# A change to a kernel

A Trainium2 kernel in raw Bass. Each change is traced through the code before it is run; then its result is given, and at the end why.

## The inputs

From the reference program:

~~~python
D_MODEL = 2048
BATCH = 1
SEQ = 256
DEPTH = 2
CHUNK = 64
Q_BLOCK = 128
N_MEM = 256
MAX_OFFSET = 4096
H_A = 4
DK_A = 64
DV_A = 2 * DK_A
H_B = 6
D_B = 128
FORGET_BIAS_CENTRE = 2.0
H_C = 6
Q_LORA = 512
KV_LORA = 256
D_NOPE = 64
D_ROPE = 32
DV_C = 128
ROPE_THETA = 10000.0
D_MIX = H_A * DV_A + H_B * D_B + H_C * DV_C
SPLIT_SIZES = (H_A * 2 * DK_A, H_A * 2 * DK_A, H_A * DV_A,
               H_B * D_B, H_B * D_B, H_B * D_B, H_B,
               Q_LORA, KV_LORA, D_ROPE)
D_IN = 2 * H_A * 2 * DK_A + H_A * DV_A + 3 * H_B * D_B + H_B + Q_LORA + KV_LORA + D_ROPE
N_BUCKETS = 32
MAX_DISTANCE = 512
H_X = 4
D_X = 128
D_FF = 4096
CONV_W = 3
EPS = 1e-6
NEG_INF = -1e30
kernel_name = "hymba_style_diff_fox_mla_streaming_trunk"
_drawn_inputs = setup_inputs
def setup_inputs(seed: int = 0) -> dict:
    key = jax.random.key(seed)
    ks = jax.random.split(key, 22)
    f32 = jnp.float32
    def nrm(k, shape, scale):
        return jax.random.normal(k, shape, f32) * scale
    def gain(k, shape):
        return 1.0 + 0.05 * jax.random.normal(k, shape, f32)
    x = nrm(ks[0], (BATCH, SEQ, D_MODEL), 1.0)
    mem = nrm(ks[1], (BATCH, N_MEM, D_MODEL), 1.0)
    offset = jax.random.randint(ks[2], (BATCH, 1), 0, MAX_OFFSET, dtype=jnp.int32)
    positions = offset + jnp.arange(SEQ, dtype=jnp.int32)[None, :]
    rel_bias = nrm(ks[3], (N_BUCKETS, H_A), 0.5)
    w_in = nrm(ks[4], (DEPTH, D_MODEL, D_IN), D_MODEL ** -0.5)
    b_forget = FORGET_BIAS_CENTRE + 0.5 * jax.random.normal(ks[5], (DEPTH, H_B), f32)
    lam = nrm(ks[6], (DEPTH, 4, DK_A), 0.1)
    q_norm = gain(ks[7], (DEPTH, Q_LORA))
    kv_norm = gain(ks[8], (DEPTH, KV_LORA))
    w_uq = nrm(ks[9], (DEPTH, Q_LORA, H_C * (D_NOPE + D_ROPE)), Q_LORA ** -0.5)
    w_ukv = nrm(ks[10], (DEPTH, KV_LORA, H_C * (D_NOPE + DV_C)), KV_LORA ** -0.5)
    head_norm = gain(ks[11], (DEPTH, D_MIX))
    w_out = nrm(ks[12], (DEPTH, D_MIX, D_MODEL), D_MIX ** -0.5)
    norm_gains = gain(ks[13], (DEPTH, 6, D_MODEL))
    mem_norm = gain(ks[14], (DEPTH, D_MODEL))
    wq_x = nrm(ks[15], (DEPTH, D_MODEL, H_X * D_X), D_MODEL ** -0.5)
    wkv_x = nrm(ks[16], (DEPTH, D_MODEL, 2 * H_X * D_X), D_MODEL ** -0.5)
    wo_x = nrm(ks[17], (DEPTH, H_X * D_X, D_MODEL), (H_X * D_X) ** -0.5)
    w_up = nrm(ks[18], (DEPTH, D_MODEL, 2 * D_FF), D_MODEL ** -0.5)
    conv_w = nrm(ks[19], (DEPTH, CONV_W, 2 * D_FF), CONV_W ** -0.5)
    conv_b = nrm(ks[20], (DEPTH, 2 * D_FF), 0.02)
    w_down = nrm(ks[21], (DEPTH, D_FF, D_MODEL), D_FF ** -0.5)
    return {"x": x, "mem": mem, "positions": positions, "rel_bias": rel_bias,
            "w_in": w_in, "b_forget": b_forget, "lam": lam, "q_norm": q_norm,
            "kv_norm": kv_norm, "w_uq": w_uq, "w_ukv": w_ukv, "head_norm": head_norm,
            "w_out": w_out, "norm_gains": norm_gains, "mem_norm": mem_norm,
            "wq_x": wq_x, "wkv_x": wkv_x, "wo_x": wo_x, "w_up": w_up,
            "conv_w": conv_w, "conv_b": conv_b, "w_down": w_down}
def setup_inputs(seed=0):
    import zlib
    import numpy as np
    out = dict(_drawn_inputs(seed))
    spreads = {}
    factors = {'conv_b': 2.82}
    for name, (base, spread) in spreads.items():
        noise = np.random.default_rng([zlib.crc32(name.encode()), seed]).standard_normal(out[name].shape)
        drawn = base * np.exp(spread * noise) if base else spread * noise
        out[name] = jnp.asarray(drawn.astype(out[name].dtype))
    for name, factor in factors.items():
        out[name] = (out[name] * factor).astype(out[name].dtype)
    return out
~~~

## The kernel

This version passes the check below. Parts that the changes do not touch are left out, as marked.

~~~python
from contextlib import ExitStack
import numpy as np
import concourse.bass as bass
from concourse import mybir
F32 = mybir.dt.float32
F32R = mybir.dt.float32r
BF16 = mybir.dt.bfloat16
I32 = mybir.dt.int32
ALU = mybir.AluOpType
ACT = mybir.ActivationFunctionType
AX = mybir.AxisListType.X
P = 128
D, SEQ, DEPTH = 2048, 256, 2
TB = SEQ // P
KC = D // P
H_A, DK_A, H_B, D_B, H_C = 4, 64, 6, 128, 6
# ... lines 17 to 20 left out
HEADS = H_A + H_B + H_C
# ... lines 22 to 27 left out
W_IN_GROUPS = [
# ... lines 29 to 37 left out
N_IN = sum(g[2] for g in W_IN_GROUPS)
P_OUT = N_IN
P_MEMK = P_OUT + 32
P_WQ = P_MEMK + 8
# ... lines 42 to 44 left out
UPG = 16
# ... lines 46 to 64 left out
C_FSGN = C_H1 + DEPTH * KC
C_FSUB, C_FLO, C_FA, C_FONE, C_FNEG, C_FPOS = [C_FSGN + 1 + i for i in range(5)] + [C_FSGN + 6 + H_B]
NCONST = C_FPOS + H_B
# ... lines 68 to 70 left out
HEAD_SEQ = [("C", h) for h in range(H_C)] + [("B", h) for h in range(H_B)] + [("A", h) for h in range(H_A)]
# ... lines 72 to 77 left out
BATCHES = {H_A + H_B: (HEADS, H_C - 1), H_A: (H_A + H_B, H_C + H_B - 1), 0: (H_A, HEADS - 1)}
# ... lines 79 to 113 left out
def layer_steps(layer):
    after = {}
    def at(p, *steps):
        after.setdefault(p, []).extend(steps)
    ends = {}
    p = 0
    for gi, (name, _, n, _, _) in enumerate(W_IN_GROUPS):
        p += n
        ends[name] = p - 1
        at((10 if layer else 12) if name == "cq" else p - 1, ("evac", gi))
    if layer == 0:
        at(4, ("params",))
        at(5, ("tables",))
        at(7, ("x_stats", 0, 0))
# ... lines 128 to 134 stand in the diff
            at(p + 3, ("bias", i))
        for i, p in enumerate((7, 12, 14, 19)):
            at(p, ("trig", i))
    at(12 if layer else 14, ("latent", "squares_q"))
    for i, part in ((0, "squares"), (2 if layer else 3, "rstd"), (4 if layer else 5, "scale"), (5, "rope_k")):
# ... lines 140 to 142 left out
    for i, part in enumerate(("abs", "exp", "one", "ln", "log_f")):
# ... lines 144 to 171 left out
    at(o_at[-1], ("osq", HEADS - 1), ("load_gain", 0), ("onorm", 0))
    at(98, ("head_T", 6), ("head_T", 7))
    at(99, ("load_mem",))
    at(P_OUT + 13, ("evac", G_OUT))
    at(P_OUT + 15, ("evac", G_OUT + 1))
    for i in range(8):
        at(P_OUT + 18 + i, ("mem_T", i))
    if layer == 0:
        at(P_OUT + 2, ("load_mem_rows",))
# ... lines 181 to 187 stand in the diff
    at(P_MEMK + 7, ("evac", G_MEMK + 1))
    for i in range(8):
        at(P_MEMK + i // 2, ("upd", 0, i))
        at(P_MEMK + 3 + i // 2, ("h2", i))
# ... lines 192 to 198 stand in the diff
        at(P_MEMV + (0 if h < 2 else 1), ("XS", h))
        at(P_MEMV + 1 + h, ("XN", h))
        at(P_MEMV + 3 + h, ("XT", h))
# ... lines 202 to 206 left out
    for p in range(P_UP - 2):
        if layer > 0 and p < 8:
            continue
        if layer > 0 and p == 8:
            steps += LAYER_TURN
        steps.append(("mm", p))
        steps.extend(sorted(after.get(p, []), key=lambda s: s[0] != "evac"))
# ... lines 214 to 230 left out
    _, kind, _, ch, w = W_IN_GROUPS[gi]
# ... lines 232 to 236 left out
    for layer in range(DEPTH):
# ... lines 238 to 248 left out
GROUP = {g[0]: i for i, g in enumerate(W_IN_GROUPS)}
# ... lines 250 to 269 left out
        self.eng, self.sem, self.n = eng, sem, 0
    def done(self, ins):
        ins.then_inc(self.sem, 1)
        self.n += 1
        self.eng.wait_ge(self.sem, self.n)
def build(nc, stream, x_in, x_t_in, mem_in, mem_t_in, pos_in, consts_in, cols_in, rows_in, lam_in, gains_in, out):
    with ExitStack() as ctx:
        def sem(name):
            return ctx.enter_context(nc.semaphore(name))
        base = (nc.sbuf_base + 31) // 32 * 32
        K = 1024
        def sb(name, shape, off, dt=F32):
            n = int(np.prod(shape[1:])) * (2 if dt == BF16 else 4)
            assert base + off + n <= nc.sbuf_usable_end, (name, off, n)
            return nc.alloc_sbuf_tensor_at(name, shape, dt, offset=base + off)
# ... lines 285 to 291 left out
        BIG = 112 * K
        qa_t = sb("qa_t", [P, 4, SEQ], BIG)
        ka_t = sb("ka_t", [P, 4, SEQ], BIG + 4 * K)
        qb_t = sb("qb_t", [P, 6, SEQ], BIG + 8 * K)
        kb_t = sb("kb_t", [P, 6, SEQ], BIG + 14 * K)
# ... lines 297 to 302 left out
        o_t = sb("o_t", [P, HEADS, 2, SEQ], BIG, F32R)
# ... lines 304 to 306 left out
        k_cat = sb("k_cat", [P, TB, H_C, DQ_C], BIG + 12 * K + 768)
        rope_a = sb("rope_a", [P, TB, H_C, HR], BIG + 17 * K + 512)
        rope_b = sb("rope_b", [P, TB, H_C, HR], BIG + 18 * K + 256)
        rope_c = sb("rope_c", [P, TB, H_C, HR], BIG + 19 * K)
# ... lines 311 to 318 stand in the diff
        past_edge = sb("past_edge", [P, SEQ], BIG + 24 * K)
        dtab = sb("dtab", [P, 3, H_A], BIG + 25 * K)
        dpart = sb("dpart", [P, 3, H_A], BIG + 25 * K + 64, BF16)
# ... lines 322 to 335 left out
        act_t = sb("act_t", [P, 2 * KC, 2, SEQ], BIG, F32R)
        gain_f = sb("gain_f", [P, D], 176 * K)
        y_f = sb("y_f", [P, 8, TB, 256], 96 * K)
# ... lines 339 to 346 stand in the diff
        rm_t = sb("rm_t", [P, SEQ], SCR + 12 * K)
        junk_o = sb("junk_o", [P, TB, P], SCR + 15 * K)
        up_lo = sb("up_lo", [P, 4, SEQ], SCR)
        up_u = sb("up_u", [P, 4, SEQ], SCR + 4 * K)
        up_c = sb("up_c", [P, 4, SEQ], SCR + 8 * K)
        up_g = sb("up_g", [P, 2, SEQ], SCR + 12 * K)
        up_a = sb("up_a", [P, 2, SEQ], SCR + 14 * K)
# ... lines 354 to 359 left out
        mask_b = small("mask_b", [P, 384])
        mask_c = small("mask_c", [P, 384])
        ident = small("ident", [P, P])
        r_t = small("r_t", [P, SEQ])
        cols = small("cols", [P, NCOL])
        rows = small("rows", [P, NROW])
        consts = small("consts", [P, NCONST])
# ... lines 367 to 378 left out
        rst_x = small("rst_x", [P, TB])
        rst_m = small("rst_m", [P, TB])
# ... lines 381 to 394 left out
        z_f = small("z_f", [P, TB, H_B])
        e_f = small("e_f", [P, TB, H_B])
        z_w = small("z_w", [P, TB, 4, 32])
# ... lines 398 to 417 left out
        rstx_ready = sem("rstx_ready")
        rstm_ready = sem("rstm_ready")
# ... lines 420 to 458 left out
        f_abs = sem("f_abs")
        f_exp = sem("f_exp")
# ... lines 461 to 467 stand in the diff
        osq_ready = sem("osq_ready")
        on_ready = sem("on_ready")
        xm_ready = sem("xm_ready")
        xpn_ready = sem("xpn_ready")
        up_free = [sem(f"up_free{i}") for i in range(2)]
# ... lines 473 to 491 left out
        def acc_read(l, g):
            return acc_free[acc_slot(l, g)], (l * NGROUPS + g) // 2 + 2
        def item_read(l, item):
            w = ITEM[(l, item)]
            return bank_free[w % 4], w // 4 + 2
        def item_done(l, item):
            return bank_done, ITEM[(l, item)] + 1
# ... lines 499 to 516 left out
        def tsplit_job(item, layer):
            kind, i = item
            two = [2 * i, 2 * i + 1]
            if kind in ("h1", "h1_0", "h1_1"):
                at = C_H1 + layer * KC
                return h_t, two, [consts[:, at + c:at + c + 1] for c in two]
            if kind == "h2":
# ... lines 524 to 529 left out
                heads = HEAD_ORDER[2 * i:2 * i + 2]
                return o_t, heads, [cols[:, CHEAD + h:CHEAD + h + 1] for h in heads]
            if kind == "latent_T":
# ... lines 533 to 538 stand in the diff
        def _(sp):
            sp.dma_start(raw[:, 0, :], stream[0]).then_inc(landed[0], 16)
            sp.dma_start(x_t[:, 0:2, :], x_t_in[:, 0:2, :]).then_inc(x_t_here[0], 16)
# ... lines 542 to 577 left out
        def _(pe):
            pe.sem_inc(split_free, SPL)
# ... lines 580 to 592 left out
            for l in range(DEPTH):
# ... lines 594 to 604 left out
                def nat_mm(g, slot, c0, src, chunks, width, first, last, col=0, woff=0, tbs=range(TB)):
                    hi = w_hi[:, slot, woff:woff + len(chunks) * width].rearrange("p (c n) -> p c n", n=width)
                    lo = w_lo[:, slot, woff:woff + len(chunks) * width].rearrange("p (c n) -> p c n", n=width)
                    for j, c in enumerate(chunks):
                        f, e = first and j == 0, last and j == len(chunks) - 1
                        for tb in tbs:
                            dst = acc(l, g, tb)[:, col:col + width]
# ... lines 612 to 629 left out
                def tile_ready(item):
                    pe.wait_ge(*item_read(l, item))
# ... lines 632 to 663 left out
                                tile_ready(("h1", j))
# ... lines 665 to 713 left out
                def piece(p):
# ... lines 715 to 723 left out
                    elif p < P_MEMV:
                        k, j = (p - P_MEMK) // 4, (p - P_MEMK) % 4
                        src, tiles = (m_t, "mem_T") if k < 2 else (h2_t, "h2")
# ... lines 727 to 754 left out
                    else:
                        j = p - P_UP
                        if j == 0:
                            pe.wait_ge(*acc_read(l, G_WO + 2))
                            pe.wait_ge(up_free[0], l * (UPG // 2) + 1)
# ... lines 760 to 783 left out
                def x_tile(step):
# ... lines 785 to 789 left out
                    else:
                        pe.wait_ge(*x_block(l, {"h2": 0, "h3": 1}[kind], i))
                    x_transposes(take_bank(step), i)
                for step in LAYER_STEPS[l]:
# ... lines 794 to 831 left out
                    elif kind == "bias":
# ... lines 833 to 836 left out
                        for part in range(3):
                            for s in range(4):
                                mm = pe.matmul(b[32 * s:32 * s + 32, :], tab_bd[:, part, :], ind[:, i % 2, 512 * s:512 * s + 512],
# ... lines 840 to 853 stand in the diff
                        h = step[1]
                        pe.wait_ge(*acc_read(l, G_MEMK + h // 2))
                        pe.wait_ge(*acc_read(l, G_WQ + h // 2))
# ... lines 857 to 870 left out
                    elif kind == "XO":
# ... lines 872 to 874 left out
                        for h in range(H_X):
                            pe.wait_ge(*item_read(l, ("XT", h)))
# ... lines 877 to 879 left out
                        pe.wait_ge(*acc_read(l, G_MEMV))
# ... lines 881 to 884 left out
                    elif kind == "latent_T":
                        pe.wait_ge(c_scaled, l + 1)
                        b = take_bank(step)
                        for kk, c in enumerate(LATENT_CHUNKS[step[1]]):
                            src = cq[:, :, c * P:(c + 1) * P] if c < 4 else ckv[:, :, (c - 4) * P:(c - 3) * P]
# ... lines 890 to 892 left out
                    elif kind == "latent_qk_T":
# ... lines 894 to 896 left out
                        for a, src in enumerate((q_nat, k_cat)):
                            for tb in range(TB):
                                mm = pe.transpose(b[0:DQ_C, a * SEQ + tb * P:a * SEQ + (tb + 1) * P], src[:, tb, h, :], ident[:])
                        mm.then_inc(bank_done, 1)
                    elif kind == "forget_scan":
                        pe.wait_ge(lf_ready, l + 1)
                        b = take_bank(step)
                        for tb in range(TB):
                            mm = pe.transpose(b[:, tb * P:(tb + 1) * P], z_w[:, tb].rearrange("p g h -> p (g h)"), ident[:])
                        mm.then_inc(bank_done, 1)
                    elif kind == "S":
                        hk, h = HEAD_SEQ[step[1]]
                        if hk == "A":
                            pe.wait_ge(*acc_read(l, GROUP[f"qa{h // 2}"]))
                            pe.wait_ge(*acc_read(l, GROUP[f"ka{h // 2}"]))
# ... lines 912 to 918 stand in the diff
                            b = take_bank(("S", job))
                            m = job[1]
                            for tb, (o, nk) in enumerate(((0, P), (P, SEQ))):
                                dst, q = b[:, o:o + nk], slice(tb * P, (tb + 1) * P)
                                if hk == "A":
# ... lines 924 to 931 stand in the diff
                    elif kind == "T":
                        n = step[1]
                        slot = score_tile_slot(n)
# ... lines 935 to 939 left out
                        for t, o in enumerate((0, P, 2 * P)):
                            mm = pe.transpose(b[:, t * P:(t + 1) * P], s_sb[:, slot, o:o + P], ident[:])
                        mm.then_inc(bank_done, 1)
                    elif kind == "O":
                        n = step[1]
                        hk, h = HEAD_SEQ[n]
                        v = {"A": va, "B": vb, "C": vc}[hk]
                        for name in {"A": ["va"], "B": ["vb", "vbf"], "C": ["ukv0", "ukv1", "ukv2"]}[hk]:
                            pe.wait_ge(*acc_read(l, GROUP[name]))
                        pe.wait_ge(*item_read(l, ("T", n)))
# ... lines 950 to 968 left out
                for b in range(4):
                    if b != r_bank:
                        pe.wait_ge(*item_read(*LAST_ITEMS[(l, b)]))
                pe.wait_ge(up_free[1], l * (UPG // 2) + 1)
                for j in range(8):
                    up_piece(1, j, P_UP + 8 + j, last_bank=r_bank if j == 0 else None)
                pe.sem_inc(gate, 1)
                with pe.Fori(0, UPG // 2 - 1) as i:
                    for half in (0, 1):
                        pe.wait_ge(up_free[half], l * (UPG // 2) + i + 2)
                        for j in range(8):
                            up_piece(half, j, i * 16 + (P_UP + 16 + 8 * half + j))
                pe.wait_ge(up_free[0], l * (UPG // 2) + UPG // 2 + 1)
                for k in range(4):
                    g = G_DOWN + k
                    take_acc(g)
                    for j in range(16 if k < 3 else 14 if l < DEPTH - 1 else LAST_BY_TILE):
                        take_piece(P_DOWN + 16 * k + j)
                        if k == 0:
                            pe.wait_ge(act_ready, l * UPG + j + 1)
                        nat_mm(g, j % SPL, 0, act_t, [2 * j, 2 * j + 1], 512, j == 0, j == 15).then_inc(split_free, 1)
                pe.wait_ge(up_free[1], l * (UPG // 2) + UPG // 2 + 1)
# ... lines 991 to 995 left out
        def _(act):
            def split_hi(slot, rslot, landed_count, piece_count, width=PW):
                act.wait_ge(landed[rslot], landed_count)
                act.wait_ge(split_free, piece_count)
                act.activation(w_hi[:, slot, 0:width], raw[:, rslot, 0:width], ACT.Copy).then_inc(hi_ready, 1)
            act.dma_start(consts[:], consts_in).then_inc(first_here, 16)
# ... lines 1002 to 1013 left out
            def x_t_chunk(c):
                act.wait_ge(x_t_here[c // 2 if c < 4 else c // 4 + 1], 16)
                act.activation(h_t[:, c, 0, :], x_t[:, c, :], ACT.Copy, scale=tsplit_job(("h1", c // 2), 0)[2][c % 2]).then_inc(x_t_hi, 1)
            for p in range(SPL):
# ... lines 1018 to 1022 left out
                act.activation(w_hi[:, p, 0:512], raw[:, p, 0:512], ACT.Copy).then_inc(half_hi, 1)
                if p < 2:
                    x_t_chunk(2 * p)
                act.activation(w_hi[:, p, 512:1024], raw[:, p, 512:1024], ACT.Copy).then_inc(hi_ready, 1)
# ... lines 1027 to 1032 left out
            for l in range(DEPTH):
# ... lines 1034 to 1040 left out
                def read_bank(item):
                    act.wait_ge(*item_done(l, item))
                    return bank(l, item)
                def free_bank(ins, item):
                    ins.then_inc(bank_free[ITEM[(l, item)] % 4], 1)
# ... lines 1046 to 1103 left out
                for step in LAYER_STEPS[l]:
# ... lines 1105 to 1118 left out
                    elif kind == "evac":
# ... lines 1120 to 1126 left out
                        if gi == G_MEMV:
                            act.wait_ge(rstm_ready, 1)
                            act.wait_ge(memv_first, l + 1)
                            act.activation(vx[:, 0, :], acc(l, gi, 0), ACT.Copy, scale=rst_m[:, 0:1]).then_inc(vx_first, 1)
                            group_done(gi)
                            act.activation(vx[:, 1, :], acc(l, gi, 1), ACT.Copy, scale=rst_m[:, 1:2]).then_inc(acc_free[acc_slot(l, gi)], 1)
# ... lines 1133 to 1142 left out
                        if scaled:
                            act.wait_ge(rstx_ready, l * 3 + 1)
# ... lines 1145 to 1170 left out
                    elif kind == "bias":
                        i = step[1]
                        b = read_bank(step)
                        dst = bias_raw0[:, i, :] if i < 2 else bias_raw1[:, i - 2, :]
                        act.activation(dst, b, ACT.Copy).then_inc(bias_out, 1)
                        act.wait_ge(bias_out, i + 1)
                        act.sem_inc(bank_free[ITEM[(l, step)] % 4], 1)
                    elif kind == "y_scale":
                        tb = step[1]
                        act.wait_ge(root_ready, 2 * l + tb + 1)
                        for i in POOLED:
                            act.activation(y_a[:, i, tb, :], y_a[:, i, tb, :], ACT.Copy, scale=rst[:, tb:tb + 1]).then_inc(y_scaled, 1)
# ... lines 1183 to 1185 left out
                    elif step == ("latent", "squares_q"):
                        act.wait_ge(*acc_read(l, GROUP["cq"]))
# ... lines 1188 to 1191 left out
                    elif step == ("latent", "squares"):
                        act.wait_ge(*acc_read(l, GROUP["ckv"]))
# ... lines 1194 to 1197 left out
                    elif step == ("latent", "scale"):
                        act.wait_ge(rst_ready, l + 1)
                        for tb in range(TB):
                            act.activation(cq[:, tb, :], cq[:, tb, :], ACT.Copy, scale=rst[:, tb:tb + 1])
                        for tb in range(TB):
                            ins = act.activation(ckv[:, tb, 0:256], ckv[:, tb, 0:256], ACT.Copy, scale=rst[:, 2 + tb:3 + tb])
# ... lines 1204 to 1207 left out
                        x_stats(*step[1:])
                    elif kind == "lam":
                        act.wait_ge(lam_prod_ready, l + 1)
# ... lines 1211 to 1217 stand in the diff
                        col = {"A": 0, "B": H_A, "C": H_A + H_B}[hk] + h
                        act.wait_ge(*item_read(l, ("O", n)))
                        if n > 0:
                            act.wait_ge(osq_ready, l * HEADS + n)
# ... lines 1222 to 1225 left out
                    elif kind == "root_table":
                        act.activation(lamv[:, 5:6], ident[:, 0:1], ACT.Sqrt)
                    elif kind == "load_gain":
                        if step[1] == 0:
                            act.wait_ge(*item_done(l, ("O", HEADS - 1)))
                        else:
                            act.wait_ge(*acc_read(l, G_OUT + 3))
                        act.dma_start(gain_a[:], gains_in[l * 3 + step[1]].partition_broadcast(P)).then_inc(gain_here, 16)
                    elif kind == "load_mem":
                        act.wait_ge(*item_done(l, ("head_T", 7)))
                        act.dma_start(m_x[:], mem_t_in).then_inc(mem_x_here, 16)
                    elif kind == "load_mem_rows":
                        act.wait_ge(*pieces_used(l, P_OUT))
                        act.dma_start(m_nat[:], mem_in.rearrange("(t p) d -> p t d", p=P)).then_inc(mem_here, 16)
                    elif kind == "mem_T":
                        i = step[1]
                        act.wait_ge(*pieces_used(l, P_OUT))
                        act.wait_ge(mem_sq, 2)
                        act.wait_ge(mem_x_here, l * 16 + 16)
                        dst, chunks, gains = tsplit_job(step, l)
# ... lines 1246 to 1274 left out
                    elif step == ("forget", "exp"):
                        act.wait_ge(f_abs, l + 1)
                        act.activation(e_f[:], e_f[:], ACT.Exp, scale=-1.0).then_inc(f_exp, 1)
                    elif step == ("forget", "ln"):
                        act.wait_ge(f_one, l + 1)
                        act.activation(e_f[:], e_f[:], ACT.Ln).then_inc(f_ln, 1)
# ... lines 1281 to 1288 left out
                    elif kind == "T":
                        n = step[1]
                        b = read_bank(step)
                        if n >= 1:
                            act.wait_ge(*item_done(l, ("O", n - 1)))
# ... lines 1294 to 1296 left out
                def up_tail(i, half, j):
                    g = i * 2 + half
                    if j == 0:
                        act.wait_ge(*pieces_used(l, i * 16 + (P_UP + 8 * half + 8)))
                        act.wait_ge(up_free[1 - half], l * (UPG // 2) + i + (1 + half))
                        act.activation(up_lo[:], ps[:, 4 * half:4 * half + 4, SEQ:2 * SEQ], ACT.Copy).then_inc(up_lo_ready, 1)
                    if j == 3:
                        act.wait_ge(up_conv_ready, l * UPG + g + 1)
                        act.activation(up_g[:], up_c[:, 0:2, :], ACT.Gelu_apprx_tanh).then_inc(up_gelu_ready, 1)
                    if j == 5:
                        act.wait_ge(up_mul_ready, l * UPG + g + 2)
                        act.activation(act_t[:, bass.ds(2 * g, 2), 0, :], up_a[:], ACT.Copy).then_inc(up_hi_ready, 1)
# ... lines 1309 to 1335 left out
        def _(dve):
# ... lines 1337 to 1347 left out
            def lo_tile(dst, chunks, gains, b):
                for kk, c in enumerate(chunks):
                    src, hi = b[:, kk * SEQ:(kk + 1) * SEQ], dst[:, c, 0, :].bitcast(F32)
# ... lines 1351 to 1363 left out
                dve.scalar_tensor_tensor(h_t[:, c, 1, :], x_t[:, c, :], tsplit_job(("h1", c // 2), 0)[2][c % 2],
                                         h_t[:, c, 0, :].bitcast(F32), ALU.mult, ALU.subtract).then_inc(x_t_done, 1)
# ... lines 1366 to 1440 left out
            for l in range(DEPTH):
# ... lines 1442 to 1446 left out
                def read_bank(item):
                    dve.wait_ge(*item_done(l, item))
                    return bank(l, item)
                def free_bank(ins, item):
                    ins.then_inc(bank_free[ITEM[(l, item)] % 4], 1)
# ... lines 1452 to 1457 left out
                def t_evac(g, dst, factors):
                    dve.wait_ge(t_lo_ready, l * len(T_GROUPS) + T_GROUPS.index(g) + 1)
                    st.done(dve.tensor_tensor(dst, ps[:, 2 * acc_slot(l, g):2 * acc_slot(l, g) + 2, 0:SEQ], t_lo[:], ALU.add))
                    dve.tensor_tensor(dst, dst, factors[:].unsqueeze(1).to_broadcast([P, 2, SEQ]), ALU.mult).then_inc(
                        acc_free[acc_slot(l, g)], 1)
                def y_gain(g, yk, yt, gt):
# ... lines 1464 to 1476 left out
                    dve.sem_inc(acc_free[acc_slot(l, g)], 1)
# ... lines 1478 to 1480 left out
                def y_part(layer, k):
                    dve.wait_ge(*last_square(layer, k, -1))
# ... lines 1483 to 1485 left out
                    dve.sem_inc(ypart_ready, 1)
                def y_root(layer, k, tb):
                    c = slice(tb, tb + 1)
                    dve.wait_ge(*last_square(layer, k, tb))
                    dve.tensor_scalar(nvar[:, c], ysq[:, tb, 3:4], -0.5 / D, ypart[:, tb, 2:3], ALU.mult, ALU.add)
                    dve.wait_ge(ydev_ready, layer * 4 + (2 * k + tb - 1))
# ... lines 1492 to 1494 left out
                def x_part(k):
# ... lines 1496 to 1498 left out
                    dve.sem_inc(xpart_ready, 1)
                def x_root(k):
# ... lines 1501 to 1510 left out
                    dve.sem_inc(rstx_ready, 1)
                def y_last(layer, k, tb):
                    yt, gt = (y_a, gain_a) if k == 1 else (y_f, gain_f)
                    dve.wait_ge(*last_square(layer, k, tb))
                    st.done(dve.tensor_tensor(yt[:, 6:8, tb, :], acc(layer, last_group(k), tb).rearrange("p (b n) -> p b n", n=256),
                                              gt[:, 1536:2048].rearrange("p (b n) -> p b n", n=256), ALU.mult))
                def upd_tile(k, tb, i):
# ... lines 1518 to 1521 left out
                    if k == 1 and i == 0:
                        dve.sem_inc(root_ready, 1)
# ... lines 1524 to 1529 left out
                for step in LAYER_STEPS[l]:
# ... lines 1531 to 1546 left out
                    elif kind == "y_last":
                        k, tb = step[1:]
                        y_last(l if k == 1 else l - 1, k, tb)
                        if tb == 1:
                            dve.sem_inc(acc_free[acc_slot(l if k == 1 else l - 1, last_group(k))], 1)
                    elif kind == "upd_tile":
                        upd_tile(*step[1:])
                    elif kind == "evac":
                        gi = step[1]
                        if gi >= G_OUT:
                            if gi < G_MEMK:
# ... lines 1558 to 1569 stand in the diff
                                y_gain(gi, 4 + gi - G_WO, y_a, gain_a)
                            continue
# ... lines 1572 to 1578 stand in the diff
                        i = step[1]
                        tb, blk, rows_of, keys = BIAS_ROUNDS[i]
                        if i >= 2:
                            dve.wait_ge(*item_done(l, ("bias", i - 2)))
# ... lines 1583 to 1585 left out
                        at = posg[:, tb, :, rows_of * blk:rows_of * blk + rows_of].unsqueeze(3).to_broadcast(shape)
                        key = past_edge[:, 0:keys].unsqueeze(1).unsqueeze(1).to_broadcast(shape)
# ... lines 1588 to 1595 left out
                    elif step == ("trig", 2):
                        turn_rest(1, 0.0)
                        dve.sem_inc(setup_dve, 1)
                    elif step == ("latent", "rstd"):
                        dve.wait_ge(lat_sq, l + 1)
                        rsqrt(rst[:, 0:4], 0, 4, [(ssq[:, 0:2], Q_LORA, 2), (ssq[:, 2:4], KV_LORA, 2)])
                        dve.sem_inc(rst_ready, 1)
                    elif step == ("latent", "rope_k"):
                        dve.wait_ge(*acc_read(l, GROUP["ckv"]))
# ... lines 1605 to 1619 left out
                    elif kind == "x_rstd":
# ... lines 1621 to 1623 left out
                        dve.sem_inc(rstx_ready, 1)
# ... lines 1625 to 1628 left out
                    elif kind == "mem_rstd":
                        dve.wait_ge(mem_sq, 2)
                        rsqrt(rst_m[:], 8, 8 + TB, [(ssq[:, 0:TB], D, TB)])
                        dve.sem_inc(rstm_ready, 1)
                    elif kind == "y_rstd":
                        y_rstd()
                    elif kind == "upd" and step[1] == 1 and step[2] in POOLED:
                        dve.wait_ge(*x_block(l, 1, step[2] - 1))
                        dve.wait_ge(*x_pooled(l, step[2]))
                        dve.sem_inc(x_ready, 1)
                    elif kind == "upd":
                        x_update(y_f if step[1] == 2 else y_a, step[2])
                    elif kind == "lam":
                        if l > 0:
                            dve.wait_ge(*item_read(l, ("h1", 7)))
# ... lines 1644 to 1656 left out
                    elif kind == "XN":
                        h = step[1]
                        dve.wait_ge(*item_read(l, ("XS", h)))
# ... lines 1660 to 1663 left out
                    elif kind == "rope_q":
                        dve.wait_ge(*acc_read(l, GROUP["uq0"]))
                        dve.wait_ge(*acc_read(l, GROUP["uq1"]))
# ... lines 1667 to 1677 left out
                    elif kind == "k_cat":
                        dve.wait_ge(*acc_read(l, GROUP["ukv2"]))
                        for tb in range(TB):
                            ins = dve.tensor_copy(k_cat[:, tb, :, D_NOPE:], kr[:, tb:tb + 1, :].to_broadcast([P, H_C, D_ROPE]))
                        ins.then_inc(k_cat_ready, 1)
                    elif step == ("forget", "abs"):
                        dve.wait_ge(*acc_read(l, GROUP["vbf"]))
                        bf = rows[:, RBF:RBF + H_B].unsqueeze(1).to_broadcast([P, TB, H_B])
                        st.done(dve.tensor_tensor(z_f[:], z_f[:], bf, ALU.add))
                        dve.scalar_tensor_tensor(e_f[:], z_f[:], -1.0, z_f[:], ALU.mult, ALU.max).then_inc(f_abs, 1)
                    elif step == ("forget", "one"):
                        dve.wait_ge(f_exp, l + 1)
                        dve.tensor_scalar(e_f[:], e_f[:], 1.0, None, ALU.add).then_inc(f_one, 1)
                        st.done(dve.tensor_scalar(z_f[:], z_f[:], 0.0, None, ALU.min))
                    elif step == ("forget", "log_f"):
# ... lines 1693 to 1717 stand in the diff
                        scale = {"A": DK_A, "B": D_B, "C": DQ_C}[hk] ** -0.5
                        if hk == "A":
                            dve.wait_ge(bias_done, 1)
                        else:
                            dve.wait_ge(setup_pool, 2)
# ... lines 1723 to 1733 stand in the diff
                            dve.tensor_reduce(nmax[:, j % 4, 0:1], s[:, 0:P], AX, ALU.max, negate=True)
                            dve.tensor_reduce(nmax[:, j % 4, 1:2], s[:, P:384], AX, ALU.max, negate=True).then_inc(s_ready, 1)
                    elif kind == "N":
                        n = step[1]
                        hk, h = HEAD_SEQ[n]
                        jl = JOB[jobs_of(n)[-1]]
                        dve.wait_ge(p_ready, l * len(JOB) + jl + 1)
                        if hk == "A":
# ... lines 1742 to 1754 left out
                    elif kind == "O":
                        n = step[1]
                        hk, h = HEAD_SEQ[n]
# ... lines 1758 to 1761 left out
                    elif kind == "onorm":
                        h0 = step[1]
                        h1, n = BATCHES[h0]
                        nh = h1 - h0
                        dve.wait_ge(osq_ready, l * HEADS + n + 1)
# ... lines 1767 to 1778 left out
                dve.wait_ge(*item_read(l, ("R", "h3")))
                dve.sem_inc(gate, 1)
                def up_split(i, half, j):
                    split_dyn(P_UP + 8 * half + SPL, j, i, 16)
                def up_tail(i, half, j):
                    g = i * 2 + half
                    if j == 0:
                        dve.wait_ge(up_lo_ready, l * UPG + g + 1)
                        dve.tensor_tensor(up_u[:], ps[:, 4 * half:4 * half + 4, 0:SEQ], up_lo[:], ALU.add).then_inc(up_sum, 1)
                        dve.wait_ge(up_sum, l * UPG + g + 1)
                        dve.tensor_tensor(up_u[:], up_u[:], r_t[:].unsqueeze(1).to_broadcast([P, 4, SEQ]), ALU.mult).then_inc(
                            up_free[half], 1)
                    if j == 2:
                        dve.wait_ge(up_aff_ready, l * UPG + g + 1)
# ... lines 1793 to 1796 left out
                        dve.wait_ge(up_tap, l * UPG + g + 1)
# ... lines 1798 to 1801 left out
                    if j == 4:
                        dve.wait_ge(up_gelu_ready, l * UPG + g + 1)
                        dve.tensor_tensor(up_a[:], up_g[:], up_c[:, 2:4, :], ALU.mult).then_inc(up_mul_ready, 1)
                    if j == 6:
                        dve.wait_ge(up_hi_ready, l * UPG + g + 1)
                        dve.tensor_tensor(act_t[:, bass.ds(2 * g, 2), 1, :], up_a[:],
                                          act_t[:, bass.ds(2 * g, 2), 0, :].bitcast(F32), ALU.subtract).then_inc(act_ready, 1)
# ... lines 1809 to 1838 left out
        def _(pool):
            pool.memset(z_w[:], 0.0).then_inc(zeros_ready, 1)
# ... lines 1841 to 1853 left out
            pool.sem_inc(setup_pool, 1)
# ... lines 1855 to 1868 left out
            pool.wait_ge(pool_step, 7)
            pool.sem_inc(bias_done, 1)
# ... lines 1871 to 1876 stand in the diff
                        c = slice(256 * i, 256 * i + 256)
                        ins = pool.tensor_tensor(x[:, tb, c], y_a[:, i, tb, :], x[:, tb, c], ALU.add)
                        if tb == 1:
                            ins.then_inc(x_pool, 1)
                with pool.Fori(0, UPG // 2) as i:
                    for half in range(2):
                        g = i * 2 + half
                        pool.wait_ge(up_mul_ready, l * UPG + g + 1)
                        pool.tensor_copy(cw[:], cols[:, bass.ds(g * 16 + CCONV, 16)]).then_inc(cw_ready, 1)
                        pool.wait_ge(cw_ready, l * UPG + g + 1)
                        pool.wait_ge(up_free[half], l * (UPG // 2) + i + 2)
                        pool.sem_inc(gate, 1)
# ... lines 1889 to 1913 left out
        for name, kind, _, chunks, _ in W_IN_GROUPS:
# ... lines 1915 to 1940 left out
def kernel(**inputs):
# ... lines 1942 to 1947 left out
    consts = np.zeros((P, NCONST), np.float32)
# ... lines 1949 to 1978 left out
        consts[rows_g, C_EDGE] = edge
# ... lines 1980 to 2006 left out
~~~

## The check

Each version is built for the chip and then run in the instruction-level simulator with its race detector on. The run must end, and the outputs must be finite and agree with the reference within bounds. A version can fail by a data race, a semaphore race, a deadlock, NaN or inf, wrong values, a read of memory that it has not written, or a refusal by the build. The simulator fills memory that was never written with NaN and refuses most reads of bytes that still belong to an earlier tile.

## Change 1, to the kernel above

~~~diff
--- before.py
+++ after.py
@@ -128,7 +128,6 @@
         at(9, ("x_stats", 0, 1))
         at(11, ("x_rstd", 0))
     at(8 if layer else 26, ("lam",))
-    at(11 if layer else 14, ("R", "h1"))
     if layer == 0:
         for i, p in enumerate((24, 26, 28, 30, 32, 34)):
             at(p, ("ind", i))
@@ -181,7 +180,6 @@
         at(P_OUT + 16, ("mem_stats", 0))
         at(P_OUT + 17, ("mem_stats", 1))
         at(P_OUT + 20, ("mem_rstd",))
-    at(P_OUT + 22, ("R", "mem"))
     at(P_OUT + 23, ("evac", G_OUT + 2))
     at(P_OUT + 31, ("evac", G_OUT + 3), ("y_rstd", 0))
     at(P_MEMK + 3, ("evac", G_MEMK))
@@ -192,7 +190,6 @@
     at(P_MEMK + 2, ("load_gain", 1), ("x_stats", 1, 0))
     at(P_MEMK + 4, ("x_stats", 1, 1))
     at(P_MEMK + 6, ("x_rstd", 1))
-    at(P_WQ + 1, ("R", "h2"))
     at(P_WQ + 3, ("evac", G_WQ))
     at(P_WQ + 7, ("evac", G_WQ + 1))
     for h in range(H_X):
@@ -311,8 +308,6 @@
         c_t = sb("c_t", [P, 6, 2, SEQ], BIG + 48 * K, F32R)
         lf_ones = sb("lf_ones", [P, SEQ], BIG + 15 * K)
         f_row = sb("f_row", [P, SEQ], BIG + 16 * K)
-        f_hi = sb("f_hi", [P, SEQ], BIG + 26 * K, F32R)
-        f_part = sb("f_part", [P, SEQ], BIG + 27 * K)
         pos_i = sb("pos_i", [P, SEQ + TB + 2 * 32], BIG + 21 * K, I32)
         pos = sb("pos", [P, SEQ + TB + 2 * 32], BIG + 22 * K + 512)
         posk, posg = pos[:, 0:SEQ], pos[:, SEQ + TB:].rearrange("p (t s r) -> p t s r", t=TB, r=8)
@@ -339,8 +334,8 @@
         SCR = 176 * K
         s_sb = sb("s_sb", [P, 3, 384], SCR)
         p_t = sb("p_t", [P, 384], SCR + 4 * K + 512)
-        fa = sb("fa", [P, SEQ], SCR + 6 * K, F32R)
-        fb = sb("fb", [P, H_B, SEQ], SCR + 7 * K, F32R)
+        f_q = sb("f_q", [P, H_B, TB], SCR + 6 * K)
+        f_k = sb("f_k", [P, H_B, SEQ], SCR + 7 * K)
         t_lo = sb("t_lo", [P, 2, SEQ], SCR + 13 * K)
         gain_a = sb("gain_a", [P, D], SCR)
         junk = sb("junk", [P, D], SCR + 8 * K, BF16)
@@ -461,7 +456,12 @@
         f_one = sem("f_one")
         f_ln = sem("f_ln")
         lf_ready = sem("lf_ready")
-        fab_ready = sem("fab_ready")
+        f_summed = sem("f_summed")
+        f_put = sem("f_put")
+        f_got = sem("f_got")
+        r_put = sem("r_put")
+        r_got = sem("r_got")
+        rm_got = sem("rm_got")
         s_ready = sem("s_ready")
         p_ready = sem("p_ready")
         pn_ready = sem("pn_ready")
@@ -533,6 +533,8 @@
                 return c_t, LATENT_CHUNKS[i], [cols[:, CQN + c:CQN + c + 1] for c in LATENT_CHUNKS[i]]
             return xo_t, [i], None
         bias_hbm0 = nc.dram_tensor("bias_hbm0", (4 * H_A, 4, 8 * P), F32, kind="Internal").ap()
+        f_hbm = nc.dram_tensor("f_hbm", (DEPTH, H_B, SEQ), F32, kind="Internal").ap()
+        r_hbm = nc.dram_tensor("r_hbm", (2 * DEPTH + 1, SEQ), F32, kind="Internal").ap()
         bias_hbm1 = nc.dram_tensor("bias_hbm1", (4 * H_A, 4, 8 * SEQ), F32, kind="Internal").ap()
         block = ctx.enter_context(nc.Block())
         @block.sync
@@ -840,14 +842,10 @@
                                                start=(part == 0), stop=(part == 2), skip_group_check=True)
                         mm.then_inc(bank_done, 1)
                     elif kind == "R":
-                        if step[1] == "mem":
-                            pe.wait_ge(rstm_ready, 1)
-                        else:
-                            pe.wait_ge(rstx_ready, l * 3 + int(step[1][1]))
-                        src = rst_m if step[1] == "mem" else rst_x
+                        pe.wait_ge(rstx_ready, l * 3 + 3)
                         b = take_bank(step)
                         for tb in range(TB):
-                            mm = pe.matmul(b[:, tb * P:(tb + 1) * P], src[:, tb:tb + 1].to_broadcast([P, P]), ident[:],
+                            mm = pe.matmul(b[:, tb * P:(tb + 1) * P], rst_x[:, tb:tb + 1].to_broadcast([P, P]), ident[:],
                                            start=True, stop=True)
                         mm.then_inc(bank_done, 1)
                     elif kind == "XS":
@@ -912,7 +910,6 @@
                         elif hk == "B":
                             pe.wait_ge(*acc_read(l, GROUP[f"qb{h // 2}"]))
                             pe.wait_ge(*acc_read(l, GROUP[f"kb{h // 2}"]))
-                            pe.wait_ge(fab_ready, l + 1)
                         else:
                             pe.wait_ge(*item_read(l, ("latent_qk_T", h)))
                         for job in jobs_of(step[1]):
@@ -924,8 +921,7 @@
                                     r = slice(m * DK_A, (m + 1) * DK_A)
                                     mm = pe.matmul(dst, qa_t[r, h, q], ka_t[r, h, 0:nk], start=True, stop=True)
                                 elif hk == "B":
-                                    pe.matmul(dst, qb_t[:, h, q], kb_t[:, h, 0:nk], start=True, stop=False)
-                                    mm = pe.matmul(dst, fa[:, q], fb[:, h, 0:nk], start=False, stop=True)
+                                    mm = pe.matmul(dst, qb_t[:, h, q], kb_t[:, h, 0:nk], start=True, stop=True)
                                 else:
                                     mm = pe.matmul(dst, qc_t[0:DQ_C, h, q], kc_t[0:DQ_C, h, 0:nk], start=True, stop=True)
                             mm.then_inc(bank_done, 1)
@@ -1211,7 +1207,7 @@
                         act.activation(lamv[:, 2:4], lamv[:, 0:2], ACT.Exp).then_inc(lam_exp_ready, 1)
                     elif kind == "R":
                         b = read_bank(step)
-                        free_bank(act.activation((rm_t if step[1] == "mem" else r_t)[:], b[:, 0:SEQ], ACT.Copy), step)
+                        free_bank(act.activation(r_t[:], b[:, 0:SEQ], ACT.Copy), step)
                     elif kind == "osq":
                         n = step[1]
                         hk, h = HEAD_SEQ[n]
@@ -1558,12 +1554,12 @@
                                 y_gain(gi, gi - G_OUT, y_a, gain_a)
                             elif gi < G_WQ:
                                 if gi == G_MEMK:
-                                    dve.wait_ge(*item_read(l, ("R", "mem")))
+                                    dve.wait_ge(rm_got, 16 * (l + 1))
                                 k = gi - G_MEMK
                                 t_evac(gi, kx_t[:, 2 * k:2 * k + 2, :], rm_t)
                             elif gi < G_MEMV:
                                 if gi == G_WQ:
-                                    dve.wait_ge(*item_read(l, ("R", "h2")))
+                                    dve.wait_ge(r_got, 16 * (2 * l + 2))
                                 k = gi - G_WQ
                                 t_evac(gi, qx_t[:, 2 * k:2 * k + 2, :], r_t)
                             elif gi >= G_WO:
@@ -1572,7 +1568,7 @@
                         name = W_IN_GROUPS[gi][0]
                         if W_IN_GROUPS[gi][1] == "T":
                             if name == "qb0":
-                                dve.wait_ge(*item_read(l, ("R", "h1")))
+                                dve.wait_ge(r_got, 16 * (2 * l + 1))
                             t, i = {"qa": qa_t, "ka": ka_t, "qb": qb_t, "kb": kb_t}[name[:2]], int(name[2])
                             t_evac(gi, t[:, 2 * i:2 * i + 2, :], r_t)
                     elif kind == "ind":
@@ -1693,25 +1689,15 @@
                         dve.wait_ge(f_ln, l + 1)
                         wide = [P, 4, H_B]
                         for tb in range(TB):
-                            ins = dve.tensor_tensor(z_w[:, tb, :, 0:H_B], z_f[:, tb:tb + 1, :].to_broadcast(wide),
-                                                    e_f[:, tb:tb + 1, :].to_broadcast(wide), ALU.subtract)
+                            ins = dve.tensor_tensor(z_w[:, tb, :, 0:H_B], e_f[:, tb:tb + 1, :].to_broadcast(wide),
+                                                    z_f[:, tb:tb + 1, :].to_broadcast(wide), ALU.subtract)
                         ins.then_inc(lf_ready, 1)
                     elif kind == "forget_scan":
                         b = read_bank(step)
                         st.done(dve.memset(lf_ones[:], 1.0))
-                        ins = dve.tensor_tensor_scan(f_row[:], lf_ones[:], b[:, 0:SEQ], 0.0, ALU.mult, ALU.add)
-                        free_bank(ins, step)
+                        free_bank(dve.tensor_tensor_scan(f_row[:], lf_ones[:], b[:, 0:SEQ], 0.0, ALU.mult, ALU.add), step)
                         dve.wait_ge(*item_read(l, step))
-                        fc = [consts[:, c:c + 1] for c in (C_FSGN, C_FSUB, C_FLO, C_FA, C_FONE)]
-                        st.done(dve.tensor_scalar(f_row[:], f_row[:], fc[0], None, ALU.mult))
-                        st.done(dve.tensor_copy(f_hi[:], f_row[:]))
-                        st.done(dve.tensor_scalar(f_part[:], f_hi[:].bitcast(F32), fc[1], None, ALU.mult))
-                        st.done(dve.scalar_tensor_tensor(f_part[:], f_row[:], fc[2], f_part[:], ALU.mult, ALU.add))
-                        dve.tensor_scalar(fa[:], f_part[:], fc[3], fc[4], ALU.mult, ALU.add)
-                        for h in range(H_B):
-                            ins = dve.tensor_scalar(fb[:, h, :], f_part[:], consts[:, C_FNEG + h:C_FNEG + h + 1],
-                                                    consts[:, C_FPOS + h:C_FPOS + h + 1], ALU.mult, ALU.add)
-                        ins.then_inc(fab_ready, 1)
+                        dve.sem_inc(f_summed, 1)
                     elif kind == "S":
                         n = step[1]
                         hk, h = HEAD_SEQ[n]
@@ -1723,11 +1709,18 @@
                         tile = bias[:, h, :] if hk == "A" else (mask_b if hk == "B" else mask_c)[:]
                         for job in jobs_of(n):
                             j = JOB[job]
-                            b = read_bank(("S", job))
                             if j >= 3:
                                 prev = next(m for (m, mm_) in JOB if JOB[(m, mm_)] == j - 3)
                                 dve.wait_ge(*item_done(l, ("T", prev)))
                             s = s_sb[:, j % 3, :]
+                            if hk == "B":
+                                dve.wait_ge(f_got, 32 * (l + 1))
+                                for tb, (o, nk) in enumerate(((0, P), (P, SEQ))):
+                                    ins = dve.scalar_tensor_tensor(s[:, o:o + nk], f_k[:, h, 0:nk], f_q[:, h, tb:tb + 1],
+                                                                   mask_b[:, o:o + nk], ALU.subtract, ALU.add)
+                                st.done(ins)
+                                tile = s
+                            b = read_bank(("S", job))
                             ins = dve.scalar_tensor_tensor(s, b[:, 0:384], float(scale), tile, ALU.mult, ALU.add)
                             free_bank(ins, ("S", job))
                             dve.wait_ge(*item_read(l, ("S", job)))
@@ -1871,6 +1864,30 @@
             for l in range(DEPTH):
                 pool.wait_ge(par_here, l * 48 + 48)
                 pool.sem_inc(gate, 1)
+                def factor_row(n, src, dst, here):
+                    pool.dma_start(r_hbm[n].rearrange("(t p) -> p t", p=P), src[:], allow_slow_non_contiguous=True).then_inc(r_put, 16)
+                    pool.wait_ge(r_put, 16 * (n + 1))
+                    pool.dma_start(dst[:], r_hbm[n].partition_broadcast(P)).then_inc(here, 16)
+                pool.wait_ge(rstx_ready, l * 3 + 1)
+                if l > 0:
+                    pool.wait_ge(up_free[0], l * (UPG // 2) + 1)
+                    pool.wait_ge(up_free[1], l * (UPG // 2) + 1)
+                factor_row(3 * l, rst_x, r_t, r_got)
+                pool.wait_ge(f_summed, l + 1)
+                pool.dma_start(f_hbm[l], f_row[0:H_B, :]).then_inc(f_put, 16)
+                pool.wait_ge(f_put, 16 * (l + 1))
+                pool.dma_start(f_k[:].rearrange("p h s -> p (h s)"),
+                               f_hbm[l].rearrange("h s -> (h s)").partition_broadcast(P)).then_inc(f_got, 16)
+                pool.dma_start(f_q[:], f_hbm[l].rearrange("h (t p) -> p h t", p=P), allow_slow_non_contiguous=True).then_inc(f_got, 16)
+                if l == 0:
+                    pool.wait_ge(rstm_ready, 1)
+                    factor_row(1, rst_m, rm_t, rm_got)
+                else:
+                    pool.wait_ge(*item_done(l, ("O", HEADS - 1)))
+                    pool.dma_start(rm_t[:], r_hbm[1].partition_broadcast(P)).then_inc(rm_got, 16)
+                pool.wait_ge(rstx_ready, l * 3 + 2)
+                pool.wait_ge(*acc_read(l, GROUP["ka1"]))
+                factor_row(3 * l + 2 if l == 0 else 4, rst_x, r_t, r_got)
                 for tb in range(TB):
                     for i in POOLED:
                         pool.wait_ge(y_scaled, 4 * l + 2 * tb + i - 2)
~~~

### Trace

**Step 1. Inventory, in diff order.**
- `layer_steps`: the steps ("R","h1"), ("R","mem") and ("R","h2") go. `ITEM` numbering and PSUM bank rotation shift.
- `f_hi` and `f_part` go. `fa` and `fb` become `f_q` [128,6,2] at SCR+6K and `f_k` [128,6,256] at SCR+7K. `f_row` stays at BIG+16K.
- `fab_ready` goes. `f_summed`, `f_put`, `f_got`, `r_put`, `r_got` and `rm_got` arrive.
- DRAM `f_hbm` (2,6,256) and `r_hbm` (5,256) arrive.
- PE: "R" serves h3 only. The B-head score drops the `fa`/`fb` matmul and its wait.
- ACT: "R" writes only `r_t`.
- DVE: evacuations wait on `rm_got` or `r_got`; `z_w` changes sign; the scan ends in `f_summed`; B scores are seeded in `s`.
- Pool: `factor_row` DMAs, an `f_row` store and two reloads, for each layer.

**Step 2. Semaphore counts.** `factor_row` takes n = 0, 1, 2 at l=0 and 3, 4 at l=1. `r_put` reaches 16, 32, 48, 64, 80, and the wait `16 * (n + 1)` asks for exactly those. Five rows exist. `r_got` reaches 16, 32, 48, 64; qb0 asks 16 and 48, G_WQ asks 32 and 64. `rm_got` is 16, then 32. `f_got` grows by 32 per layer, and `32 * (l + 1)` demands both DMAs in full. Every count matches, and no partial total is used.

**Step 3. Sign and layout.** `z_w` is now e − z, which is −log f, so the scan gives −F. `f_k[p,h,k]` = −F[k] on every partition, and `f_q[p,h,t]` = −F[128t+p]. The seed is (f_k − f_q) + mask = F[q] − F[k] + mask. For tb=0 the columns are 0:128 with keys 0:128; for tb=1 they are 128:384 with keys 0:256. This agrees with the PE layout. The partitions 0:6 stored are group 0 of the transposed `z_w`, one row per head. The values are right.

**Step 4. Seeding of `s`.** Is slot j%3 overwritten while PE still reads it? The T wait for job j−3 precedes the seed. `st.done(ins)` waits before `s` is read as `tile`. The operands are fp32 SBUF with a [P,1] scalar; the later instruction has one PSUM input. Legal and ordered.

**Step 5. Scratch overlaps.** `f_k` is SCR+7K to 13K and `rm_t` is SCR+12K to 13K, so head 5 overlaps `rm_t`. At l=0 the `rm_t` load waits on `rstm_ready`, which DVE raises at P_OUT+20, behind the B scores and many completed DVE ops. At l=1 it waits for the last O, which lies behind all scores. `gain_a` loads after the last O. These overlaps are ordered.

**Step 6. `r_t` and `rst_x`.** The h2 load into `r_t` waits on ka1's release, incremented by the multiply that reads `r_t`. Whether ka1 is the last T group lies in omitted lines. At l=1 the h1 load waits for both `up_free` at 9. `rst_x` is rewritten by DVE only after its `r_got` waits, and those follow the read that fed `r_hbm`.

**Step 7. Deadlock through Pool's order.** Pool enters the layer loop after `pool.wait_ge(pool_step, 7)`, part of the bias setup, whose last DVE round is at step 34 and whose bias step is at 37. DVE's qb0 evacuation now needs Pool. If qb0 were evacuated before step 34, the two would wait on each other. The group table is omitted. By width, cq 8, ckv about 6, vb 8, vbf about 6, uq about 4, ukv 3 and qb0 4 pieces would put that evacuation near 38, after the rounds. This is not closed by a printed line. The other Pool worry is the h2 wait standing before the pooled additions. Those follow `y_scaled`, which depends on `root_ready`, raised for k == 1 only, the stage after h2. No cycle there.

**Step 8. Who may overwrite `f_row` while the DMA reads it?** `f_row` is BIG+16K to 17K. `kb_t` starts at BIG+14K with 1K per head, so heads 2 and 3 are BIG+16K to 18K. kb1's evacuation, `t_evac(gi, t[:, 2 * i:2 * i + 2, :], r_t)`, writes exactly over `f_row`. `k_cat` runs from BIG+12K+768 for 2·6·96·4 = 4608 bytes, to 17K+256, and also covers `f_row`.

The scan must come before kb1's evacuation, or it would destroy keys that B head 2 needs. `lf_ones` at BIG+15K similarly sits on head 1, so the scan precedes kb0's evacuation too.

Formerly all `f_row` readers were DVE instructions, each followed by `st.done`, so a later DVE write followed them. Now the reader is `pool.dma_start(f_hbm[l], f_row[0:H_B, :])`, released by `f_summed`. DVE goes on at once after `dve.sem_inc(f_summed, 1)`.

**Step 9. Is there a wait between that read and the overwrite?** Only Pool waits on `f_put`. On DVE the first wait implying the read is finished is `dve.wait_ge(f_got, 32 * (l + 1))`, inside S for a B head. The `r_got` wait at qb0 concerns the earlier `factor_row` and says nothing about `f_row`. `rm_got` comes far later. Omitted lines are unchanged and cannot name the new semaphores.

So kb1 is protected only if DVE's first B score precedes it. `HEAD_SEQ` puts six C heads first. `k_cat` also shares bytes with `qb_t` and `kb_t`, so C operands must be finished before those bytes are reused. Sixteen heads spread from roughly step 38 to the nineties give about three steps per head, so B head 0 falls in the fifties, while kb1 after qb0, kb0, qb1 would be near 50. If the scan instead came before `k_cat` is written, that write would be the unordered one, since the C heads precede any `f_got` wait. The exact positions are omitted, so this is likely rather than proven.

The Trainium skill says a DMA's data movement is ordered for others only by its full completion semaphore, so DVE running past `f_summed` has no order with the DMA's read.

**Step 10. Remaining places.** The bank rotation is computed from the step list, and PE, ACT and DVE use the same `ITEM`. The DRAM round trips wait for the full 16 before each reload. DMA touches only SBUF and DRAM.

**Step 11. Weighing.** Counts, signs, seeding and scratch overlaps hold. The lifetime of `f_row` was extended from DVE's own queue to a DMA while `kb_t` and `k_cat` still reuse its bytes, with no printed wait covering that. The forecast is a data race on `f_row`, DMA read against DVE write. The Pool ordering deadlock of step 7 ranks second, since it needs an early qb0.

Verdict before the run: it fails with a data race (chance of passing: 30 in 100).

### Result

The version failed with a data race.

~~~text
RaceCondition: Single-core race (core 0)
READ(f_row_76) without proper synchronization with prior op WRITE(k_cat_70) which is Activation instruction #121, but this READ is only synchronized with Activation instructions through #116. The current op is SDMA packets on SWDGE queue 0 (qPoolDynamic) engines 0,1,2,3,4,5 (#18 on engine 0).
Prior Instruction I-9681 : ACT Activation out=[dt.float32@k_cat_70_set+960:[[1152, 128], [96, 2], [1, 64]]] in=[dt.float32@ps_set+512:[[4096, 128], [192, 2], [1, 64]], 0, 1, 0] func=ActivationFunctionType.Copy 
Current Instruction I-15740 :  PL DMACopy wait:S[f_summed]>=1 out=[dt.float32@f_hbm_set:[[256, 6], [1, 256]]] in=[dt.float32@f_row_76_set:[[256, 6], [1, 256]]] queue=qPoolDynamic mode=Copy oob_is_err=True cce_op=AluOpType.bypass single_packet=False ant_dge_precooked=False  update:S[f_put]+=16
~~~

## Trying a fix

Steps 8 and 9 found this: `k_cat_70_set+960` is Activation #121's write into the bytes of `f_row`, while the `f_hbm` store knows Activation only through #116. `f_row` needs bytes untouched until `f_put`; those of `f_k` qualify, and blocking DVE might deadlock with the bias setup.

~~~diff
--- before.py
+++ after.py
@@ -308,5 +308,4 @@
         c_t = sb("c_t", [P, 6, 2, SEQ], BIG + 48 * K, F32R)
         lf_ones = sb("lf_ones", [P, SEQ], BIG + 15 * K)
-        f_row = sb("f_row", [P, SEQ], BIG + 16 * K)
         pos_i = sb("pos_i", [P, SEQ + TB + 2 * 32], BIG + 21 * K, I32)
         pos = sb("pos", [P, SEQ + TB + 2 * 32], BIG + 22 * K + 512)
@@ -337,4 +336,5 @@
         f_q = sb("f_q", [P, H_B, TB], SCR + 6 * K)
         f_k = sb("f_k", [P, H_B, SEQ], SCR + 7 * K)
+        f_row = sb("f_row", [P, SEQ], SCR + 7 * K)
         t_lo = sb("t_lo", [P, 2, SEQ], SCR + 13 * K)
         gain_a = sb("gain_a", [P, D], SCR)
~~~

Of `f_k`, `f_row` now shares only head 0, whose load Pool issues after the full `f_put`. The old `fb` held these bytes from the same DVE step until the B scores, so neither `k_cat` nor `kb_t` nor `o_t` can reach them. No space or count is added. The remaining risk is a fault hidden so far, such as the reload of `r_t` or the order of Pool's later waits; a pass is more likely than not. Chance of passing: 72 in 100.

The patched version passed the check.

The patch cures the fault: `f_row` leaves `k_cat`'s bytes, and its new neighbour `f_k` is loaded only after the full `f_put` wait that the change already had. It adds no wait. Steps 8 and 9 found the overlap and the missing wait; that the writer is an Activation instruction comes from the message alone. That nothing else uses the bytes at `SCR + 7 * K` between the scan and the load of `f_k` rests partly on left-out lines, and the passing run agrees with it. The run confirms the check's verdict, not a chip's, since the patched version was not run on one. The deadlock feared from blocking DVE rests on left-out step positions and was not tested.

## Why change 1 failed

The rule that decides the case is in the Trainium skill's page on DMA: the data of a DMA is known to have moved only once its full semaphore increment has arrived. `f_summed` comes before the store and says nothing of its end. Before the change DVE read `f_row` itself, the last read closed by `st.done`, and left-out lines likely ordered ACT's write after DVE.

A chip could store wrong forget sums, depending on timing.

The trace in hindsight. The outcome was reached, but the favoured pair was not the reported one. Step 8 decided it: the extent of `k_cat` to 17K+256 and a DMA reader released by `f_summed` hold. Step 9's conditional, "If the scan instead came before `k_cat` is written", fits the message.

Step 11 misses in "DMA read against DVE write": the message names an Activation write. Steps 8 and 9 looked for protection in DVE's queue, though ACT fills part of `k_cat`.

Step 7's "near 38" and step 9's "near 50" are guesses over omitted tables. The patched version keeps the Pool order that feeds the qb0 evacuation and ends its run, so step 7's deadlock is absent there. Step 9's kb1 overlap was not reported, and disappears with the move.

To carry over. When a buffer's reader moves from a compute engine to a DMA, list every tensor sharing its bytes and every engine writing them. Each later writer on a compute engine must be ordered after the DMA's completion, not merely after the signal that released it.
